# A change to a kernel

A Trainium2 kernel in Tile. Each change is traced through the code before it is run; then its result is given, and at the end why.

## The inputs

From the reference program:

~~~python
D_MODEL = 1024
BATCH = 1
SEQ = 512
DEPTH = 1
N_META = 16
EPS = 1e-6
DA_HEADS = 4
DA_HEAD_DIM = 64
DA_V_DIM = 2 * DA_HEAD_DIM
DA_WIDTH = DA_HEADS * DA_V_DIM
ROPE_THETA = 500000.0
ROPE_DIM = DA_HEAD_DIM // 4
Q_BLOCK = 128
GLA_HEADS = 4
GLA_DK = 64
GLA_DV = 128
GLA_WIDTH = GLA_HEADS * GLA_DV
GLA_GATE_RANK = 16
GLA_TAU = 16.0
GLA_CHUNK = 64
MIX_WIDTH = DA_WIDTH + GLA_WIDTH
IN_SIZES = (DA_HEADS * 2 * DA_HEAD_DIM, DA_HEADS * 2 * DA_HEAD_DIM, DA_WIDTH, GLA_HEADS * GLA_DK, GLA_HEADS * GLA_DK, GLA_WIDTH, GLA_WIDTH, GLA_GATE_RANK, GLA_GATE_RANK)
IN_WIDTH = sum(IN_SIZES)
PEER_HEADS = 8
PEER_NKEYS = 128
PEER_EXPERTS = PEER_NKEYS * PEER_NKEYS
PEER_KEY_DIM = 128
PEER_TOPK = 16
PEER_BLOCK = 256
kernel_name = 'hymba_diffattn_gla_peer_encoder'
_drawn_inputs = setup_inputs
def setup_inputs(seed: int = 0) -> dict:
    key = jax.random.key(seed)
    ks = jax.random.split(key, 24)
    nrm = lambda k, shape, s: jax.random.normal(k, shape, jnp.float32) * s
    gain = lambda k, shape: 1.0 + 0.02 * jax.random.normal(k, shape, jnp.float32)
    return {
        'x': nrm(ks[0], (BATCH, SEQ, D_MODEL), 1.0),
        'meta_tokens': nrm(ks[1], (N_META, D_MODEL), 1.0),
        'ln1_w': gain(ks[2], (DEPTH, D_MODEL)),
        'w_in': nrm(ks[3], (DEPTH, D_MODEL, IN_WIDTH), D_MODEL ** -0.5),
        'da_lambda_q1': nrm(ks[4], (DEPTH, DA_HEAD_DIM), 0.1),
        'da_lambda_k1': nrm(ks[5], (DEPTH, DA_HEAD_DIM), 0.1),
        'da_lambda_q2': nrm(ks[6], (DEPTH, DA_HEAD_DIM), 0.1),
        'da_lambda_k2': nrm(ks[7], (DEPTH, DA_HEAD_DIM), 0.1),
        'da_subln_w': gain(ks[8], (DEPTH, DA_V_DIM)),
        'gla_gate_w2_f': nrm(ks[9], (DEPTH, GLA_GATE_RANK, GLA_HEADS * GLA_DK), GLA_GATE_RANK ** -0.5),
        'gla_gate_b_f': nrm(ks[10], (DEPTH, GLA_HEADS * GLA_DK), 0.1),
        'gla_gate_w2_b': nrm(ks[11], (DEPTH, GLA_GATE_RANK, GLA_HEADS * GLA_DK), GLA_GATE_RANK ** -0.5),
        'gla_gate_b_b': nrm(ks[12], (DEPTH, GLA_HEADS * GLA_DK), 0.1),
        'gla_norm_w': gain(ks[13], (DEPTH, GLA_DV)),
        'w_out': nrm(ks[14], (DEPTH, MIX_WIDTH, D_MODEL), MIX_WIDTH ** -0.5),
        'ln2_w': gain(ks[15], (DEPTH, D_MODEL)),
        'peer_w_q': nrm(ks[16], (DEPTH, D_MODEL, PEER_HEADS * 2 * PEER_KEY_DIM), D_MODEL ** -0.5),
        'peer_sub_keys': nrm(ks[17], (DEPTH, PEER_HEADS, 2, PEER_NKEYS, PEER_KEY_DIM), PEER_KEY_DIM ** -0.5),
        'peer_u': nrm(ks[18], (DEPTH, PEER_EXPERTS, D_MODEL), D_MODEL ** -0.5),
        'peer_v': nrm(ks[19], (DEPTH, PEER_EXPERTS, D_MODEL), PEER_HEADS ** -0.5),
        'final_norm_w': gain(ks[20], (D_MODEL,)),
    }
def setup_inputs(seed=0):
    import zlib
    import numpy as np
    out = dict(_drawn_inputs(seed))
    spreads = {}
    factors = {'da_subln_w': 31.382,
     'gla_gate_b_f': 2.972,
     'gla_gate_b_b': 3.164,
     'gla_norm_w': 44.652,
     'final_norm_w': 25.839,
     'ln2_w': 18.465}
    for name, (base, spread) in spreads.items():
        noise = np.random.default_rng([zlib.crc32(name.encode()), seed]).standard_normal(out[name].shape)
        drawn = base * np.exp(spread * noise) if base else spread * noise
        out[name] = jnp.asarray(drawn.astype(out[name].dtype))
    for name, factor in factors.items():
        out[name] = (out[name] * factor).astype(out[name].dtype)
    return out
~~~

## The kernel

This version passes the check below. Parts that the changes do not touch are left out, as marked.

~~~python
import math
from contextlib import ExitStack
import numpy as np
import concourse.bass as bass
import concourse.tile as tile
from concourse import mybir
F32 = mybir.dt.float32
F32R = mybir.dt.float32r
F16 = mybir.dt.float16
BF = mybir.dt.bfloat16
I32 = mybir.dt.int32
I16 = mybir.dt.int16
U32 = mybir.dt.uint32
AF = mybir.ActivationFunctionType
ALU = mybir.AluOpType
AX = mybir.AxisListType
SYNC = mybir.DependencyInfo(mybir.DependencyClass.Sync, mybir.DependencyReason.DATA)
PSUM = bass.MemoryType.PSUM
DRAM = bass.MemoryType.DRAM
P = 128
D = 1024
KD = D // P
T = 512
NT = T // P
NM = 16
TM = T + NM
EPS = 1e-6
H = 4
LAM0 = 0.2
PH = 8
NK = 128
TOPK = 16
NE = NK * NK
LEVELS = [64, 32, 16, 8, 4, 2, 1]
ND = T - P
GS = 2.0 ** 14
SB = 3
AHEAD = 2
LAG = 3
GP = 0
C1 = 3.0
WB = 3
WL = 1
SC = 4
TK = 1, 1, 1, 1
TG = 6
TQ = 4
GA = 4
NSTG = 2
ET = 4
RI = 100
VS = 4
VR = 5
VG = 6
RA = 0.4
RV = 0.5
RUV = 2.6
LA = 40
NCAND = 80
G1 = 11
W0 = 2
TCA = {'schedule_with_timeline_sim': True}
WS = 3
ATAG = 'apa'
BL = 32
OB = 8
TE = 4
DN = 3
DM = 4
PF = 3, 13, 2
PG = 33, 49, 1
PU = 100
def _emit(ctx, tc, I, out, dbg=None, stop=None):
    nc = tc.nc
    dbg = dbg or {}
    def dump(name, src):
        if name in dbg:
            nc.sync.dma_start(out=dbg[name], in_=src)
    cst = ctx.enter_context(tc.tile_pool(name="cst", bufs=1))
    stm = ctx.enter_context(tc.tile_pool(name="stm", bufs=3))
    big = ctx.enter_context(tc.tile_pool(name="big", bufs=1))
    drm = ctx.enter_context(tc.tile_pool(name="drm", bufs=1, space=DRAM))
    psum = {}
    def bank(shape=(P, 512), tag="a"):
        pool, bufs = psum[tag]
        return pool.tile(list(shape), F32, name="bank" + tag, tag="bank" + tag, bufs=bufs)
    def load_c(name, shape, dt=F32):
        t_ = cst.tile(list(shape), dt, name=name)
        nc.sync.dma_start(out=t_, in_=I[name])
        return t_
    def load_b(name, n):
        t_ = cst.tile([P, n], F32, name=name)
        nc.sync.dma_start(out=t_, in_=I[name].to_broadcast([P, n]))
        return t_
    def fetch(src):
        raw = stm.tile([P, 1024], F32, name="raw", tag="raw", bufs=3)
        nc.sync.dma_start(out=raw, in_=src)
        return raw
    def stream(src, bufs=SB, eng=None, raw=None):
        raw = fetch(src) if raw is None else raw
        hi = stm.tile([P, 1024], F32R, name="hi", tag="hi", bufs=bufs)
        nc.scalar.copy(hi, raw)
        lo = stm.tile([P, 1024], F32R, name="lo", tag="lo", bufs=bufs)
        (eng or nc.vector).tensor_sub(lo, raw, hi.bitcast(F32))
        return hi, lo
    plan, ready = [], []
    def nxt():
        while plan and len(ready) < AHEAD + 1:
            ready.append(stream(*plan.pop(0)))
        return ready.pop(0)
    def mm3(o, ah, al, bh, bl, start, stop):
        nc.tensor.matmul(o, lhsT=ah, rhs=bh, start=start, stop=False)
        nc.tensor.matmul(o, lhsT=ah, rhs=bl, start=False, stop=False)
        return nc.tensor.matmul(o, lhsT=al, rhs=bh, start=False, stop=stop)
    def split(hi, lo, src, eng=None):
        nc.scalar.copy(hi, src)
        (eng or nc.vector).tensor_sub(lo, src, hi.bitcast(F32))
    def rstd(dst, ss, n):
        nc.scalar.activation(dst, ss, AF.Ln, scale=1.0 / n, bias=eps[:dst.shape[0]])
        nc.scalar.activation(dst, dst, AF.Exp, scale=-0.5)
        nc.vector.tensor_scalar(ss, ss, 1.0 / n, EPS, op0=ALU.mult, op1=ALU.add)
        nc.vector.tensor_mul(ss, ss, dst)
        nc.vector.scalar_tensor_tensor(ss, ss, -0.5, dst, op0=ALU.mult, op1=ALU.mult)
        nc.vector.scalar_tensor_tensor(dst, ss, 1.5, dst, op0=ALU.add, op1=ALU.mult)
    nc.scalar.preload_act_table_set("natural_log_exp_and_others")
    ident = cst.tile([P, P], F32, name="ident")
    eps = cst.tile([P, 1], F32, name="eps")
    nc.vector.memset(eps, EPS)
    hn0 = cst.tile([P, D], F32, name="hn0")
    acc0 = cst.tile([P, D], F32, name="acc0")
    idx = cst.tile([P, NK], I32, name="idx")
    sact = cst.tile([P, NK], F32, name="sact")
    ln2 = cst.tile([P, KD], F32, name="ln2")
    io16 = cst.tile([P, TOPK], F32, name="io16")
    act_hi = big.tile([P, KD, TM], F32R, name="act_hi", tag="act_hi")
    act_lo = big.tile([P, KD, TM], F32R, name="act_lo", tag="act_lo")
    hT_d = drm.tile([P, KD, ND], F32, name="hT_d")
    W_d = drm.tile([P, ND // BL, NK, BL], F32, name="W_d")
    A_d = drm.tile([P, NK, ND], F32, name="A_d")
    front = ExitStack()
    psf = ctx.enter_context(tc.tile_pool(name="psf", bufs=1, space=PSUM))
    psum.update(a=(psf, 4), g=(psf, 2), p=(psf, 2))
    f1 = front.enter_context(tc.tile_pool(name="f1", bufs=1))
    f2 = front.enter_context(tc.tile_pool(name="f2", bufs=2))
    def te(name, shape, dt=F32):
        return f2.tile(list(shape), dt, name=name, tag="te", bufs=TE)
    def tg(name, shape, dt=F32):
        return f2.tile(list(shape), dt, name=name, tag="tg", bufs=TG)
    def tq(name, shape, dt=F32):
        return f2.tile(list(shape), dt, name=name, tag="tq", bufs=TQ)
    def fx(name, shape, tag, dt=F32):
        return f1.tile(list(shape), dt, name=name, tag=tag)
    def top16(a, ai, sc):
        nc.vector.max(a[:, 0:8], sc)
        nc.vector.max_index(ai[:, 0:8], a[:, 0:8], sc)
        nc.vector.match_replace(sc, a[:, 0:8], sc, -3.0e38)
        nc.vector.max(a[:, 8:16], sc)
        nc.vector.max_index(ai[:, 8:16], a[:, 8:16], sc)
    def topk2(q, sm, cand, tf, eq, zs):
        ts_ = tsv[:, q].rearrange("p t h c r -> p (t h) c r")
        ti_ = tiv[:, q].rearrange("p t h c r -> p (t h) c r")
# ... lines 162 to 176 left out
        nc.vector.tensor_reduce(zs, gate, axis=AX.X, op=ALU.add)
        nc.vector.reciprocal(zs, zs)
        def th(v):
            return v.rearrange("p (t h) r -> p t h r", h=2)
        def dst(j):
            return sel[:, j, :, 2 * q:2 * q + 2, :]
        nc.vector.tensor_mul(dst(0), th(gate), th(zs[:, :, None].to_broadcast([P, PH, TOPK])))
# ... lines 184 to 209 left out
    GB = 32
    def gather(src, hk):
        r = gat[0]()
        g = nc.gpsimd.indirect_dma_start(out=r, out_offset=None, in_=src,
                                         in_offset=bass.IndirectOffsetOnAxis(ap=idx[:, hk:hk + 1], axis=0))
        if len(anchors) > 2:
            tc.add_manual_dep(g.ins, anchors[-3], SYNC, reason="pace")
        return r
    pend = []
    lag = [LAG]
    def use():
        half, hk, r = pend.pop(0)
        if half:
            nc.vector.scalar_tensor_tensor(acc0, r, sact[:, hk:hk + 1], acc0, op0=ALU.mult, op1=ALU.add)
            return
        nc.vector.tensor_tensor_reduce(r, r, hn0, scale=1.0, scalar=0.0, op0=ALU.mult, op1=ALU.add,
                                       accum_out=sact[:, hk:hk + 1])
        if hk % GB == GB - 1:
            w = slice(hk + 1 - GB, hk + 1)
            nc.scalar.activation(sact[:, w], sact[:, w], AF.Gelu)
            nc.vector.tensor_mul(sact[:, w], sact[:, w], gate0.rearrange("p h r -> p (h r)")[:, w])
    def flush():
        while pend:
            use()
    def sparse():
        for half in range(2):
            for hk in range(NK):
                if len(pend) > lag[0]:
                    use()
                pend.append((half, hk, gather(I["uv"[half]], hk)))
                yield
        flush()
    plan += [(I["win_n"][c],) for c in (4, 5)] + [(I["win_z"],)] + [(I["win_t"][c],) for c in range(8, 12)]
    plan += [(I["win_n"][c],) for c in (8, 9, 0, 1, 2, 3)] + [(I["win_t"][c],) for c in range(8)]
    plan += [(I["win_n"][c],) for c in (6, 7, 10, 11)]
    plan += [(I["wo"][c],) for c in range(8)]
    plan += [(I["wq"][c],) for c in range(16)]
    plan[:] = [(p_[0], SB, nc.gpsimd if PF[0] <= i < PF[1] and i % PF[2] == 0 or PG[0] <= i < PG[1] and i % PG[2] == 0 else None) for i, p_ in enumerate(plan)]
    ln1 = f1.tile([P, KD], F32, name="ln1")
    xT = [te("xT", [P, 2, TM]) for _ in range(KD // 2)]
    first = []
    nc.sync.dma_start(out=xT[0], in_=I["xT"][:, 0:2, :])
    nc.sync.dma_start(out=ln1, in_=I["ln1"])
    for c in range(1, KD // 2):
        if c < 3:
            first.append(fetch(plan[c - 1][0]))
        nc.sync.dma_start(out=xT[c], in_=I["xT"][:, 2 * c:2 * c + 2, :])
    xin = [fx("xa", [P, 2, D], "mixa"), fx("xb", [P, 2, D], "mixb"), fx("xm", [P, D], "grs")]
    for c in range(2):
        nc.sync.dma_start(out=xin[c], in_=I["x"][2 * c * P:2 * c * P + 2 * P, :].rearrange("(t p) d -> p t d", p=P))
    nc.sync.dma_start(out=xin[2][:NM], in_=I["meta"])
    nc.sync.dma_start(out=ident, in_=I["ident"])
    rsn = f1.tile([P, NT + 1], F32, name="rsn")
    nrs = f1.tile([P, NT + 1], F32, name="nrs")
    rsb = f1.tile([P, TM], F32, name="rsb")
    ss = f1.tile([P, NT + 1], F32, name="ss")
    nc.vector.memset(ss, 1.0)
    for k in range(KD):
        xk = xT[k // 2][:, k % 2, :]
        nc.scalar.activation(act_hi[:, k, :], xk, AF.Copy, scale=ln1[:, k:k + 1])
        nc.vector.scalar_tensor_tensor(act_lo[:, k, :], xk, ln1[:, k:k + 1], act_hi[:, k, :].bitcast(F32),
                                       op0=ALU.mult, op1=ALU.subtract)
        if k % 4 == 0:
            ready.append(stream(*plan.pop(0), raw=first[k // 4]))
    for t in range(NT + 1):
        r = P if t < NT else NM
# ... lines 276 to 279 left out
    def row_scale():
# ... lines 281 to 283 left out
        dm = f2.tile([NM, NM], F32, name="dm")
# ... lines 285 to 289 left out
        nc.tensor.matmul(b[:, :NM], lhsT=ones[:NM, :P], rhs=dm, start=True, stop=True)
        nc.scalar.copy(rsb[:, T:], b[:, :NM])
        nc.gpsimd.tensor_mul(ropc, ropc, rsb)
        nc.gpsimd.tensor_mul(rops, rops, rsb)
    nc.sync.dma_start(out=ln2, in_=I["ln2"])
    nc.sync.dma_start(out=io16, in_=I["iota"][:, :TOPK].to_broadcast([P, TOPK]))
    ropc = fx("ropc", [P, TM], "ropc")
    nc.sync.dma_start(out=ropc, in_=I["ropc"])
    rops = fx("rops", [P, TM], "rops")
    nc.sync.dma_start(out=rops, in_=I["rops"])
    rot = f1.tile([P, P], F32, name="rot")
    nc.sync.dma_start(out=rot, in_=I["rot"])
    def gemm_t(m, meta):
        hi, lo = nxt()
        hi = hi.rearrange("p (k m) -> p k m", m=P)
        lo = lo.rearrange("p (k m) -> p k m", m=P)
        res = []
        for w in ((slice(0, TM // 2), slice(TM // 2, TM)) if meta else (slice(0, T),)):
            b = bank(tag="g")[:m, :w.stop - w.start]
            for k in range(KD):
                mm3(b, hi[:, k, :m], lo[:, k, :m], act_hi[:, k, w], act_lo[:, k, w], k == 0, k == KD - 1)
            res.append((w, b))
        return res
    def proj_rope(c, meta, name):
        n = TM if meta else T
        raw = tq("rraw", [P, TM])
        dst = f1.tile([P, n], F32, name=name)
        for w, b in gemm_t(P, meta):
            nc.scalar.copy(raw[:, w], b)
            br = bank(tag="p")[:, :w.stop - w.start]
            nc.tensor.matmul(br, lhsT=rot, rhs=raw[:, w], start=True, stop=True)
            nc.vector.tensor_mul(dst[:, w], br, rops[:, w])
        nc.gpsimd.tensor_mul(raw[:, :n], raw[:, :n], ropc[:, :n])
        nc.vector.tensor_add(dst, dst, raw[:, :n])
        return dst
    def proj_half(c0, n, evac):
        parts = [nxt() for c in range(2)]
        for t in range(n):
            r = P if t < NT else NM
            cols = slice(t * P, t * P + r)
            b = bank(tag="g")
            for k in range(KD):
                hi, lo = parts[k // 4]
                w = slice((k % 4) * 256, (k % 4) * 256 + 256)
                mm3(b[:r, :256], act_hi[:, k, cols], act_lo[:, k, cols], hi[:, w], lo[:, w], k == 0, k == KD - 1)
            evac(t, r, b[:r, :256])
    lam4 = fx("lam4", [P, 4, 64], "S0")
    nc.sync.dma_start(out=lam4.rearrange("p a b -> p (a b)"), in_=I["lam"].to_broadcast([P, 256]))
    lsum = f1.tile([P, 2], F32, name="lsum")
# ... lines 339 to 343 left out
    nlam = f1.tile([P, 1], F32, name="nlam")
    nc.vector.tensor_sub(nlam, lsum[:, 1:2], lsum[:, 0:1])
    nc.vector.tensor_scalar(nlam, nlam, -LAM0, None, op0=ALU.add)
    subw = f1.tile([P, P], F32, name="subw")
    nc.sync.dma_start(out=subw, in_=I["subln"].to_broadcast([P, P]))
    nc.vector.tensor_scalar(subw, subw, 1.0 - LAM0, None, op0=ALU.mult)
    glan = f1.tile([P, P], F32, name="glan")
    nc.sync.dma_start(out=glan, in_=I["glan"].to_broadcast([P, P]))
    mixa = fx("mixa", [P, 4, T], "mixa")
    mixb = fx("mixb", [P, 4, T], "mixb")
    def attn_meta():
        smeta = f1.tile([P, 2, NT, H, NM], F32, name="smeta")
        mxm = f1.tile([P, 2, NT, H], F32, name="mxm")
        for c in range(2):
            rows = slice(64 * c, 64 * c + 64)
            b = bank(tag="p")
            for h in range(H):
                nc.tensor.matmul(b[2 * NM * h:2 * NM * (h + 1)], lhsT=kT[h][rows, T - NM:], rhs=qT[h][rows, :],
                                 start=True, stop=True)
            sT = tq("sT", [P, T])
            nc.scalar.copy(sT, b)
            b = bank((P, NT, H, 2 * NM), tag="p")
            for qt in range(NT):
                nc.tensor.transpose(out=b[:, qt].rearrange("p h m -> p (h m)"), in_=sT[:, qt * P:(qt + 1) * P],
                                    identity=ident)
            nc.scalar.copy(smeta[:, c], b[:, :, :, NM:])
        nc.vector.tensor_reduce(mxm, smeta, axis=AX.X, op=ALU.max)
        return smeta, mxm
    def attn_unit(qt, h, da, tag="a"):
        qc = slice(qt * P, (qt + 1) * P)
        s = [bank(tag=tag), bank(tag=tag)]
        sm = smeta[:, :, qt, h, :]
        for c in range(2):
            rows = slice(64 * c, 64 * c + 64)
            nc.tensor.matmul(s[c], lhsT=qT[h][rows, qc], rhs=kT[h][rows, :T], start=True, stop=True)
        mx = f2.tile([P, 2], F32, name="mx", bufs=4)
        for c in range(2):
            nc.vector.tensor_reduce(mx[:, c:c + 1], s[c], axis=AX.X, op=ALU.max)
        nb = f2.tile([P, 2], F32, name="nb", bufs=4)
        nc.vector.tensor_max(nb, mx, mxm[:, :, qt, h])
        nc.vector.tensor_scalar(nb, nb, -0.125, None, op0=ALU.mult)
        pr = te("pr", [P, 2, TM])
        z = f2.tile([P, 4], F32, name="zz", bufs=4)
        for c in range(2):
            nc.scalar.activation(pr[:, c, :T], s[c], AF.Exp, bias=nb[:, c:c + 1], scale=0.125,
                                 accum_out=z[:, c:c + 1])
            nc.scalar.activation(pr[:, c, T:], sm[:, c, :], AF.Exp, bias=nb[:, c:c + 1], scale=0.125,
                                 accum_out=z[:, 2 + c:3 + c])
        zt = f2.tile([P, 2], F32, name="zt", bufs=4)
        nc.vector.tensor_add(zt, z[:, 0:2], z[:, 2:4])
        rz = f2.tile([P, 2], F32, name="rz", bufs=4)
        nc.vector.reciprocal(rz, zt)
        sf = f2.tile([P, 1], F32, name="sf", bufs=4)
        nc.vector.scalar_tensor_tensor(sf, zt[:, 0:1], nlam, rz[:, 1:2], op0=ALU.mult, op1=ALU.mult)
        nc.vector.scalar_tensor_tensor(pr[:, 0, :], pr[:, 1, :], sf, pr[:, 0, :], op0=ALU.mult, op1=ALU.add)
        bt = s[0].rearrange("p (t n) -> p t n", n=P)
        btm = s[1][:, :P]
        bo = s[1][:, P:2 * P]
        for t in range(NT):
            nc.tensor.transpose(out=bt[:, t, :], in_=pr[:, 0, t * P:(t + 1) * P], identity=ident)
        nc.tensor.transpose(out=btm[:NM, :P], in_=pr[:, 0, T:], identity=ident)
        aT = tq("aT", [P, 4, P])
        aTm = f2.tile([NM, P], F32, name="aTm", bufs=3)
        nc.scalar.copy(aT, bt)
        nc.vector.tensor_copy(aTm, btm[:NM, :P])
        for t in range(NT + 1):
            nc.tensor.matmul(bo, lhsT=aT[:, t, :] if t < NT else aTm, rhs=vN[t][:P if t < NT else NM, h * P:(h + 1) * P],
                             start=(t == 0), stop=(t == NT))
        nc.scalar.activation(da[:, h, :], bo, AF.Copy, scale=rz[:, 0:1])
    def attn_fin(qt, da):
        ss = f2.tile([P, H], F32, name="ss4a")
        y = tq("dy", [P, H, P])
        for h in range(H):
            nc.vector.tensor_tensor_reduce(y[:, h, :], da[:, h, :], da[:, h, :], scale=1.0, scalar=0.0,
                                           op0=ALU.mult, op1=ALU.add, accum_out=ss[:, h:h + 1])
        rs = f2.tile([P, H], F32, name="rs4a")
        rstd(rs, ss, P)
        for h in range(H):
            nc.vector.scalar_tensor_tensor(y[:, h, :], da[:, h, :], rs[:, h:h + 1], subw, op0=ALU.mult, op1=ALU.mult)
        dump(f"da{qt}", y)
        b = bank((P, H, P), tag="g")
        for h in range(H):
            nc.tensor.transpose(out=b[:, h, :], in_=y[:, h, :], identity=ident)
        nc.scalar.copy(mixa[:, :, qt * P:(qt + 1) * P], b)
    w2 = tg("w2", [32, 512])
    nc.sync.dma_start(out=w2, in_=I["w2"])
    gb = f1.tile([P, 4], F32, name="gb")
    nc.sync.dma_start(out=gb, in_=I["gb"])
    msk = f1.tile([P, len(LEVELS), P], I16, name="msk")
    nc.sync.dma_start(out=msk, in_=I["msk"])
    ones = f1.tile([P, P + 1], F32, name="ones")
# ... lines 435 to 437 left out
        def ev(t, r, b):
            nc.scalar.activation(gv[:r, t, :], b, AF.Copy, scale=rsn[:r, t:t + 1])
# ... lines 440 to 457 left out
    zT = tg("zT", [32, TM])
    for w, b in gemm_t(32, True):
        nc.vector.tensor_mul(zT[:, w], b, rsb[:32, w])
    def proj_g(c, meta, scale, name):
        o = f1.tile([P, TM if meta else T], F32, name=name)
        for w, b in gemm_t(P, meta):
            nc.vector.scalar_tensor_tensor(o[:, w], b, scale, rsb[:, w], op0=ALU.mult, op1=ALU.mult)
        return o
    gk = [proj_g(8 + c, True, 1.0, f"gk{c}") for c in range(2)]
    gq = [proj_g(10 + c, False, 0.125, f"gq{c}") for c in range(2)]
    def proj_gr(pair):
        gr = fx(f"gr{pair}", [P, NT, 256], "grs")
        def ev(t, r, b):
            e = tq("sil", [P, 2, 256])
            nc.scalar.activation(e[:, 0], b, AF.Exp, scale=nrs[:, t:t + 1])
            nc.scalar.activation(e[:, 1], b, AF.Copy, scale=rsn[:, t:t + 1])
            nc.vector.tensor_scalar(e[:, 0], e[:, 0], 1.0, None, op0=ALU.add)
            nc.vector.reciprocal(e[:, 0], e[:, 0])
            nc.vector.tensor_mul(e[:, 1], e[:, 0], e[:, 1])
            nc.gpsimd.tensor_mul(gr[:, t, :].rearrange("p (h v) -> p h v", h=2),
                                 e[:, 1].rearrange("p (h v) -> p h v", h=2), glan[:, None, :].to_broadcast([P, 2, P]))
        proj_half(8 + 2 * pair, NT, ev)
        return gr
    def log_gate(dr, pair, n0, n1, garr):
        n = n1 - n0
        b = bank()
        nc.tensor.matmul(b[:, :n], lhsT=w2[:, dr * 256 + pair * P:dr * 256 + pair * P + P], rhs=zT[:, n0:n1],
                         start=True, stop=True)
        bias = gb[:, dr * 2 + pair:dr * 2 + pair + 1]
# ... lines 487 to 497 left out
    def gla_pair(pair):
        pre = []
        for dr in range(2):
            g = tg("garr", [P, 4, P + 1])
            log_gate(dr, pair, 0, T, g)
            pf = f1.tile([P, 4, P + 1], F32, name=f"pre{dr}")
# ... lines 504 to 507 left out
        gm = f2.tile([P, 1, NM + 1], F32, name="gm")
        log_gate(0, pair, T, TM, gm)
        Fm = f2.tile([P, NM + 1], F32, name="Fm")
# ... lines 511 to 513 left out
        AT = [fx(f"AT{hh}", [P, 4, P], f"AT{hh}") for hh in range(2)]
        def pairmm(q_, k_, hh):
            rows = slice(64 * hh, 64 * hh + 64)
            b = bank((P, 4, P))
            for c in range(4):
                cs = slice(c * P, (c + 1) * P)
                nc.tensor.matmul(b[:, c, :], lhsT=k_[rows, cs], rhs=q_[rows, cs], start=True, stop=True)
            return b
# ... lines 522 to 524 left out
        for li, s in enumerate(LEVELS):
            ef = te("ef", [P, 2, T])
            nb = P // (2 * s)
            E = ef[:, 0, :].rearrange("p (c b w s) -> p c b w s", c=4, b=nb, w=2)
# ... lines 529 to 548 left out
        gr = proj_gr(pair)
        yield
        qx, st = [], []
        for dr in range(2):
            A = pre[dr]
            ef = te("ef", [P, 2, T])
            E = ef[:, 0, :].rearrange("p (c w) -> p c w", c=4)
# ... lines 556 to 565 left out
            dt = f2.tile([P, 4], F32, name="dtot")
# ... lines 567 to 576 left out
            S = fx(f"S{dr}", [P, 4, P], f"S{dr}")
            if dr == 0:
                em = f2.tile([P, NM], F32, name="em")
# ... lines 580 to 584 left out
                kmn = f2.tile([NM, P], F32, name="kmn")
# ... lines 586 to 606 left out
        for hh in range(2):
# ... lines 608 to 620 left out
            ss = f2.tile([P, 4], F32, name="ss4")
# ... lines 622 to 624 left out
            rs = f2.tile([P, 4], F32, name="rs4")
            rstd(rs, ss, P)
            for c in range(4):
                nc.vector.scalar_tensor_tensor(y[:, c, :], go[:, c, :], rs[:, c:c + 1], gr[:, c, hc],
                                               op0=ALU.mult, op1=ALU.mult)
            dump(f"go{h}", y)
            b = bank((P, 4, P))
            for c in range(4):
                nc.tensor.transpose(out=b[:, c, :], in_=y[:, c, :], identity=ident)
            nc.scalar.copy(mixb[:, h, :], b.rearrange("p c n -> p (c n)"))
            yield
    for _ in gla_pair(0):
        pass
    vN = [f1.tile([P, 512], F32, name=f"vN{t}") for t in range(NT + 1)]
    for hf in range(2):
        def evv(t, r, b):
            nc.scalar.activation(vN[t][:r, hf * 256:hf * 256 + 256], b, AF.Copy, scale=rsn[:r, t:t + 1])
        proj_half(2 * hf, NT + 1, evv)
    kT = [proj_rope(c, True, f"kT{c}") for c in range(4)]
    qT = [proj_rope(4 + c, False, f"qT{c}") for c in range(4)]
    for h in range(H):
        dump(f"kT{h}", kT[h])
        dump(f"qT{h}", qT[h])
    for t in range(NT):
        dump(f"vN{t}", vN[t])
    smeta, mxm = attn_meta()
    gla1 = gla_pair(1)
    for _ in range(G1):
        next(gla1)
    ptag = ["gk0", "gk1", "gq0", "gq1", "AT0", "AT1", "S0", "S1"]
    mix_hi, mix_lo, hT, wos = [], [], [], []
    def wo_pass(c, ks):
        if c % 2 == 0:
            wos[:] = nxt()
        b = bank(tag="g")
        for j in range(4):
            w = slice(((c % 2) * 4 + j) * P, ((c % 2) * 4 + j + 1) * P)
            k = ks + j
            mm3(b, wos[0][:, w], wos[1][:, w], mix_hi[0][:, k, :], mix_lo[0][:, k, :], j == 0, j == 3)
        return b
    def wo_first(c):
        if c == 0:
            mix_hi.append(big.tile([P, KD, T], F32R, name="mix_hi", tag="act_hi"))
            mix_lo.append(big.tile([P, KD, T], F32R, name="mix_lo", tag="act_lo"))
            for k in range(4):
                split(mix_hi[0][:, 4 + k, :], mix_lo[0][:, 4 + k, :], mixb[:, k, :])
        xr = tq("xr", [P, T])
        nc.sync.dma_start(out=xr, in_=I["xT"][:, c, :T])
        b = wo_pass(c, 4)
        hc = fx(f"hT{c}", [P, T], ptag[c])
        nc.vector.tensor_add(hc, xr, b)
        hT.append(hc)
    da = None
    nw = 0
    for u in range(NT * H):
        if u % H == 0:
            da = tq("da", [P, H, P])
        attn_unit(u // H, u % H, da, ATAG[u % len(ATAG)])
        if u % H == H - 1:
            attn_fin(u // H, da)
        next(gla1, None)
        while nw < KD and u >= W0 + nw * WS:
            wo_first(nw)
            nw += 1
    for c in range(nw, KD):
        wo_first(c)
    for k in range(4):
        split(mix_hi[0][:, k, :], mix_lo[0][:, k, :], mixa[:, k, :])
    bs = bank()
    def wo_post(c, b):
        hc = hT[c]
        nc.vector.tensor_add(hc, hc, b)
        nc.sync.dma_start(out=hT_d[:, c, :], in_=hc[:, P:])
        sq = tq("sq", [P, T])
        nc.scalar.activation(sq, hc, AF.Square)
        nc.tensor.matmul(bs, lhsT=ones[:, :P], rhs=sq, start=(c == 0), stop=(c == KD - 1))
# ... lines 701 to 706 left out
    wo_post(*prev)
    def nat0(dst):
        for hf in range(2):
            b = bank((P, 4, P), tag="p")
            for k in range(4):
                nc.tensor.transpose(out=b[:, k, :], in_=hT[hf * 4 + k][:, :P], identity=ident)
            nc.scalar.copy(dst[:, hf * 512:hf * 512 + 512], b.rearrange("p k n -> p (k n)"))
# ... lines 714 to 718 left out
    hn_hi = big.tile([P, KD, T], F32R, name="hn_hi", tag="act_hi")
    hn_lo = big.tile([P, KD, T], F32R, name="hn_lo", tag="act_lo")
# ... lines 721 to 723 left out
    nat0(hn0)
    dump("hn0", hn0)
    front.close()
    if stop == "front":
        return
    w1 = ctx.enter_context(tc.tile_pool(name="w1", bufs=1))
    sel = w1.tile([P, 3, NT, PH, TOPK], F32, name="sel")
    gate0 = sel[:, 0, 0]
    w2p = ctx.enter_context(tc.tile_pool(name="w2p", bufs=2))
    mid = ExitStack()
    tk1 = mid.enter_context(tc.tile_pool(name="tk1", bufs=1))
    tk2 = mid.enter_context(tc.tile_pool(name="tk2", bufs=2))
    qst = ExitStack()
    qs = qst.enter_context(tc.tile_pool(name="qs", bufs=1))
    keys = qs.tile([P, 2 * PH, NK], F32, name="keys")
    nc.sync.dma_start(out=keys, in_=I["keys"])
    tsv = tk1.tile([P, PH // 2, NT, 2, 2, TOPK], F32, name="tsv")
    tiv = tk1.tile([P, PH // 2, NT, 2, 2, TOPK], U32, name="tiv")
    gat = [lambda: tk1.tile([P, D], F32, name="gat", tag="gat", bufs=GA)]
    def topk2w(q):
        def sm(name, dt=F32):
            return tk2.tile([P, PH, TOPK], dt, name="sm_" + name)
        return topk2(q, sm, tk2.tile([P, PH, NCAND], F32, name="cand"), tk2.tile([P, PH, 2, TOPK], BF, name="tf"),
                     tk1.tile([P, PH, TOPK, TOPK], BF, name="eq", tag="gat", bufs=GA), tk2.tile([P, PH], F32, name="zs"))
    tks = []
    for hp in range(2 * PH):
        q, hc = hp // 4, hp % 4
        hi, lo = nxt()
        hi = hi.rearrange("p (k m) -> p k m", m=P)
        lo = lo.rearrange("p (k m) -> p k m", m=P)
# ... lines 754 to 756 left out
        pq = qs.tile([P, T], F32, name="pq", bufs=2)
# ... lines 758 to 761 left out
        sc = qs.tile([P, NT, NK], F32, name="sc", bufs=SC)
# ... lines 763 to 767 left out
        for _ in range(TK[hc]):
# ... lines 769 to 771 left out
    wk = mid.enter_context(tc.tile_pool(name="wk", bufs=1))
    wk2 = mid.enter_context(tc.tile_pool(name="wk2", bufs=2))
    ioh = wk.tile([P, NK, 4], F16, name="ioh")
    iof = wk.tile([P, NK], F32, name="iof")
# ... lines 776 to 778 left out
    def residual(c2):
        hr = vp.tile([P, 2, ND], F32, name="hr", tag="vraw", bufs=VR)
        nc.sync.dma_start(out=hr, in_=hT_d[:, 2 * c2:2 * c2 + 2, :])
        for cc in range(2):
            c = 2 * c2 + cc
            for t in range(NT - 1):
                nc.tensor.matmul(vacc[t][c // 4][:, (c % 4) * P:(c % 4 + 1) * P], lhsT=hr[:, cc, t * P:(t + 1) * P],
                                 rhs=ident, start=False, stop=False, skip_group_check=True)
    def wbuild():
# ... lines 788 to 795 left out
        def prep(t, m0):
            if m0 == 0:
# ... lines 798 to 800 left out
                gT = wk2.tile([P, P], F32, name="gT")
                nc.scalar.activation(gT, tr[:, 0, :], AF.Copy, scale=GS)
                iT = wk2.tile([P, 2, P], F16, name="iT")
                nc.scalar.copy(iT, tr[:, 1:3, :])
                gh = wk2.tile([P, P], F16, name="gh")
                nc.vector.tensor_copy(gh, gT)
                gl = wk2.tile([P, P], F16, name="gl")
# ... lines 808 to 811 left out
            def tok(v):
                return v[:, m0:m0 + OB].rearrange("p (g q) -> p g q", q=4)[:, :, None, :].to_broadcast(sh)
            o12 = wk.tile([P, 2] + sh[1:], F16, name="o12", bufs=WB)
            for j in range(2):
                nc.vector.tensor_tensor(o12[:, j], tok(iT[:, j]), ioh[:, None, :, :].to_broadcast(sh), op=ALU.is_equal)
            ol = wk.tile(sh, F16, name="ol", bufs=WB)
            nc.vector.tensor_mul(ol, o12[:, 0], tok(gl))
            od = wk.tile(sh, F16, name="od", bufs=WB)
# ... lines 820 to 828 left out
        for n, (t, m0) in enumerate(steps):
# ... lines 830 to 833 left out
            if q0 == 0:
                stg = wk.tile([P, NK, BL], F32, name="stg", bufs=NSTG)
# ... lines 836 to 846 left out
    U, V = {}, {}
    gelus = []
    def u_split(i):
        if i < NK and i not in U:
            U[i] = stream(I["uT"][i], eng=nc.gpsimd if i < LA and i % PU != PU - 1 else None)
    def v_split(i):
        if i < NK and i not in V:
            raw = vp.tile([P, 1024], F32, name="vraw", tag="vraw", bufs=VR)
            nc.sync.dma_start(out=raw, in_=I["v"][i * P:(i + 1) * P, :])
            vhl = vp.tile([P, 2, 1024], F32R, name="vhl", bufs=3)
            V[i] = vhl[:, 0, :], vhl[:, 1, :]
            split(V[i][0], V[i][1], raw)
    def u_tile(i, spill):
# ... lines 860 to 868 left out
        act = w1.tile([P, ND], F32, name="act", bufs=3)
# ... lines 870 to 873 left out
    WI = 4
    vacc = []
    def v_tile(i, act, wt):
        gs_ = w2p.tile([P, ND], F32, name="gs_", tag="p2k", bufs=4)
        nc.vector.tensor_mul(gs_.rearrange("p (b n) -> p b n", n=BL), act.rearrange("p (b n) -> p b n", n=BL), wt)
        gh_ = w2p.tile([P, ND], F32R, name="gh_")
        gl_ = w2p.tile([P, ND], F32R, name="gl_")
# ... lines 881 to 894 left out
    def pull(n):
        credit[0] += n
        while credit[0] >= 1.0:
            credit[0] -= 1.0
            next(sp, None)
    def v_init():
        flush()
        mid.close()
        vp_ = ctx.enter_context(tc.tile_pool(name="vp", bufs=1))
        gat[0] = lambda: vp_.tile([P, D], F32, name="gat", tag="gat", bufs=VG)
        lag[0] = VG - 1
        vacc.extend([bank(tag="aap"[t]) for _ in range(2)] for t in range(NT - 1))
        return vp_
    WA = {}
    def w_load(b):
        if b * WI < NK and b not in WA:
            wa = vp.tile([P, 2, WI, ND], F32, name="wa", bufs=3)
            wt = wa[:, 0].rearrange("p w n -> p (w n)").rearrange("p (b w n) -> p b w n", w=WI, n=BL)
            nc.sync.dma_start(out=wt, in_=W_d[:, :, b * WI:b * WI + WI, :])
            if b * WI < LA:
                nc.sync.dma_start(out=wa[:, 1], in_=A_d[:, b * WI:b * WI + WI, :])
            WA[b] = wt, wa[:, 1]
# ... lines 917 to 954 left out
    for _ in sp:
        pass
    fnw = vp.tile([P, D], F32, name="fnw", tag="gat", bufs=VG)
    nc.sync.dma_start(out=fnw, in_=I["fnw"].to_broadcast([P, D]))
    def finish(t, src):
        o = vp.tile([P, D], F32, name="fo", tag="gat", bufs=VG)
        ss = w2p.tile([P, 2], F32, name="fss")
        for j, s_ in enumerate(src):
            nc.scalar.activation(o[:, j * 512:j * 512 + 512], s_, AF.Square, accum_out=ss[:, j:j + 1])
        rs = w2p.tile([P, 1], F32, name="frs")
        nc.vector.tensor_add(ss[:, 0:1], ss[:, 0:1], ss[:, 1:2])
        rstd(rs, ss[:, 0:1], D)
        for j, s_ in enumerate(src):
            w = slice(j * 512, j * 512 + 512)
            nc.vector.scalar_tensor_tensor(o[:, w], s_, rs, fnw[:, w], op0=ALU.mult, op1=ALU.mult)
        nc.sync.dma_start(out=out[t * P:(t + 1) * P, :], in_=o)
    pre = nc.scalar.preload_act_table_set("natural_log_exp_and_others")
    tc.add_manual_dep(pre.ins, gelus[-1], SYNC, reason="table")
# ... lines 973 to 975 left out
def _lay(inp):
# ... lines 977 to 979 left out
    def tcols(c0, n=P):
        return w[:, c0:c0 + n].reshape(KD, P, n).transpose(1, 0, 2)
# ... lines 982 to 1009 left out
    wo = a["w_out"][0]
# ... lines 1011 to 1016 left out
    o["u"] = u
    o["uT"] = u.reshape(NK, NK, KD, P).transpose(0, 3, 2, 1).reshape(NK, P, 1024)
    o["v"] = a["peer_v"][0]
    pos = np.concatenate([np.arange(NM, TM), np.arange(NM)]).astype(f)
    inv = np.power(f(500000.0), -np.arange(0, 16, 2, dtype=f) / f(16)).astype(f)
    ang = (pos[:, None] * inv[None, :]).astype(f)
    cs, sn = np.cos(ang).astype(f), np.sin(ang).astype(f)
    rc, rs = np.ones((P, TM), f), np.zeros((P, TM), f)
    rot = np.zeros((P, P), f)
    for c in range(2):
        for j in range(8):
            d0 = 64 * c + j
            rc[d0] = rc[d0 + 8] = cs[:, j]
            rs[d0] = rs[d0 + 8] = sn[:, j]
            rot[d0 + 8, d0] = -1.0
            rot[d0, d0 + 8] = 1.0
    o["ropc"], o["rops"], o["rot"] = rc, rs, rot
    m = np.zeros((P, len(LEVELS), P), np.int16)
    ii = np.arange(P)
    for li, s in enumerate(LEVELS):
        same = (ii[:, None] // (2 * s)) == (ii[None, :] // (2 * s))
        diff = (ii[:, None] // s) != (ii[None, :] // s)
        m[:, li, :] = same & diff
    o["msk"] = m
    o["ident"] = np.eye(P, dtype=f)
    o["iota"] = np.arange(NK, dtype=f).reshape(1, NK)
    return {k: np.ascontiguousarray(v) for k, v in o.items()}
def kernel(**inputs):
    import concourse.bacc as bacc
    from concourse.bass_utils import run_bass_kernel_spmd
    arrays = _lay(inputs)
    nc = bacc.Bacc("TRN2", target_bir_lowering=False, num_devices=1)
    I = {k: nc.dram_tensor(k, v.shape, mybir.dt.from_np(v.dtype), kind="ExternalInput").ap() for k, v in arrays.items()}
    out = nc.dram_tensor("out", (T, D), F32, kind="ExternalOutput").ap()
    with tile.TileContext(nc, **TCA) as tc, ExitStack() as ctx:
        _emit(ctx, tc, I, out)
    r = run_bass_kernel_spmd(nc, [arrays], core_ids=[0])
    return r.results[0]["out"].reshape(1, T, D)
~~~

## The check

Each version is built for the chip and then run in the instruction-level simulator with its race detector on. The run must end, and the outputs must be finite and agree with the reference within bounds. A version can fail by a data race, a semaphore race, a deadlock, NaN or inf, wrong values, a read of memory that it has not written, or a refusal by the build. The simulator fills memory that was never written with NaN and refuses most reads of bytes that still belong to an earlier tile. Tile gives a tile its slot at its first write; tiles of one tag take their slots in the order in which the code first writes them, while other ready work may be reordered; a deadlock over slots is found when the kernel is built.

## Change 1, to the kernel above

~~~diff
--- before.py
+++ after.py
@@ -57,14 +57,12 @@
 RUV = 2.6
 LA = 40
 NCAND = 80
-G1 = 11
-W0 = 2
 TCA = {'schedule_with_timeline_sim': True}
-WS = 3
+ORDER = 'vkqggkqggggvggugugugug' 'ukuquu' 'ukuquwuw' 'uwuwuwuw'
 ATAG = 'apa'
 BL = 32
 OB = 8
-TE = 4
+TE = 3
 DN = 3
 DM = 4
 PF = 3, 13, 2
@@ -128,8 +126,6 @@
     nc.vector.memset(eps, EPS)
     hn0 = cst.tile([P, D], F32, name="hn0")
     acc0 = cst.tile([P, D], F32, name="acc0")
-    idx = cst.tile([P, NK], I32, name="idx")
-    sact = cst.tile([P, NK], F32, name="sact")
     ln2 = cst.tile([P, KD], F32, name="ln2")
     io16 = cst.tile([P, TOPK], F32, name="io16")
     act_hi = big.tile([P, KD, TM], F32R, name="act_hi", tag="act_hi")
@@ -240,9 +236,20 @@
                 yield
         flush()
     plan += [(I["win_n"][c],) for c in (4, 5)] + [(I["win_z"],)] + [(I["win_t"][c],) for c in range(8, 12)]
-    plan += [(I["win_n"][c],) for c in (8, 9, 0, 1, 2, 3)] + [(I["win_t"][c],) for c in range(8)]
-    plan += [(I["win_n"][c],) for c in (6, 7, 10, 11)]
-    plan += [(I["wo"][c],) for c in range(8)]
+    plan += [(I["win_n"][c],) for c in (8, 9)]
+    cnt = dict.fromkeys("vkqguw", 0)
+    for step in ORDER + "w" * (KD - ORDER.count("w")):
+        n = cnt[step]
+        cnt[step] += 1
+        if step == "v":
+            plan += [(I["win_n"][c],) for c in (2 * n, 2 * n + 1)]
+        elif step in "kq":
+            plan += [(I["win_t"][n + 4 * "kq".index(step)],)]
+        elif step == "g" and n == 7:
+            plan += [(I["win_n"][c],) for c in (6, 7, 10, 11)]
+        elif step == "w" and n % 2 == 0:
+            plan += [(I["wo"][n // 2],)]
+    plan += [(I["wo"][c],) for c in range(4, 8)]
     plan += [(I["wq"][c],) for c in range(16)]
     plan[:] = [(p_[0], SB, nc.gpsimd if PF[0] <= i < PF[1] and i % PF[2] == 0 or PG[0] <= i < PG[1] and i % PG[2] == 0 else None) for i, p_ in enumerate(plan)]
     ln1 = f1.tile([P, KD], F32, name="ln1")
@@ -261,7 +268,7 @@
     nc.sync.dma_start(out=ident, in_=I["ident"])
     rsn = f1.tile([P, NT + 1], F32, name="rsn")
     nrs = f1.tile([P, NT + 1], F32, name="nrs")
-    rsb = f1.tile([P, TM], F32, name="rsb")
+    rsb = fx("rsb", [P, TM], "rr1")
     ss = f1.tile([P, NT + 1], F32, name="ss")
     nc.vector.memset(ss, 1.0)
     for k in range(KD):
@@ -297,8 +304,8 @@
     nc.sync.dma_start(out=ropc, in_=I["ropc"])
     rops = fx("rops", [P, TM], "rops")
     nc.sync.dma_start(out=rops, in_=I["rops"])
-    rot = f1.tile([P, P], F32, name="rot")
-    nc.sync.dma_start(out=rot, in_=I["rot"])
+    rrs = [fx("rr0", [P, TM], "rr0")]
+    nc.gpsimd.memset(rrs[0], 0.0)
     def gemm_t(m, meta):
         hi, lo = nxt()
         hi = hi.rearrange("p (k m) -> p k m", m=P)
@@ -310,18 +317,27 @@
                 mm3(b, hi[:, k, :m], lo[:, k, :m], act_hi[:, k, w], act_lo[:, k, w], k == 0, k == KD - 1)
             res.append((w, b))
         return res
-    def proj_rope(c, meta, name):
+    def proj_rope(c, meta):
         n = TM if meta else T
         raw = tq("rraw", [P, TM])
-        dst = f1.tile([P, n], F32, name=name)
+        dst = tq("rdst", [P, TM])
         for w, b in gemm_t(P, meta):
             nc.scalar.copy(raw[:, w], b)
-            br = bank(tag="p")[:, :w.stop - w.start]
-            nc.tensor.matmul(br, lhsT=rot, rhs=raw[:, w], start=True, stop=True)
-            nc.vector.tensor_mul(dst[:, w], br, rops[:, w])
+        rr = rrs[c % 2]
+        for d in range(0, P, 64):
+            nc.sync.dma_start(out=rr[d:d + 8, :n], in_=raw[d + 8:d + 16, :n])
+            nc.sync.dma_start(out=rr[d + 8:d + 16, :n], in_=raw[d:d + 8, :n])
+        nc.vector.tensor_mul(dst[:, :n], rr[:, :n], rops[:, :n])
         nc.gpsimd.tensor_mul(raw[:, :n], raw[:, :n], ropc[:, :n])
-        nc.vector.tensor_add(dst, dst, raw[:, :n])
-        return dst
+        nc.vector.tensor_add(dst[:, :n], dst[:, :n], raw[:, :n])
+        st_ = [f2.tile([P, T], F32R, name=f"st{'qk'[meta]}{j}") for j in range(2)]
+        lo = f2.tile([P, T], F32R, name="stl") if meta else tq("sql", [P, T], F32R)
+        for j in range(2):
+            r, x = slice(64 * j, 64 * j + 64), slice(64 - 64 * j, 128 - 64 * j)
+            nc.scalar.copy(st_[j][r], dst[r, :T])
+            nc.gpsimd.tensor_sub(lo[r], dst[r, :T], st_[j][r].bitcast(F32))
+            nc.sync.dma_start(out=st_[j][x].bitcast(F32), in_=(st_[j] if meta else lo)[r].bitcast(F32))
+        return dst, st_, lo
     def proj_half(c0, n, evac):
         parts = [nxt() for c in range(2)]
         for t in range(n):
@@ -351,36 +367,42 @@
     nc.sync.dma_start(out=glan, in_=I["glan"].to_broadcast([P, P]))
     mixa = fx("mixa", [P, 4, T], "mixa")
     mixb = fx("mixb", [P, 4, T], "mixb")
-    def attn_meta():
-        smeta = f1.tile([P, 2, NT, H, NM], F32, name="smeta")
-        mxm = f1.tile([P, 2, NT, H], F32, name="mxm")
+    smeta = f1.tile([P, H, NT, 2, NM], F32, name="smeta")
+    mxm = f1.tile([P, H, NT, 2], F32, name="mxm")
+    def proj_k(h):
+        dst, ks, kl = proj_rope(h, True)
+        kb = f2.tile([P, 2 * NM], F32, name="kb")
+        nc.gpsimd.memset(kb, 0.0)
         for c in range(2):
-            rows = slice(64 * c, 64 * c + 64)
-            b = bank(tag="p")
-            for h in range(H):
-                nc.tensor.matmul(b[2 * NM * h:2 * NM * (h + 1)], lhsT=kT[h][rows, T - NM:], rhs=qT[h][rows, :],
-                                 start=True, stop=True)
-            sT = tq("sT", [P, T])
-            nc.scalar.copy(sT, b)
-            b = bank((P, NT, H, 2 * NM), tag="p")
-            for qt in range(NT):
-                nc.tensor.transpose(out=b[:, qt].rearrange("p h m -> p (h m)"), in_=sT[:, qt * P:(qt + 1) * P],
-                                    identity=ident)
-            nc.scalar.copy(smeta[:, c], b[:, :, :, NM:])
-        nc.vector.tensor_reduce(mxm, smeta, axis=AX.X, op=ALU.max)
-        return smeta, mxm
+            nc.gpsimd.tensor_copy(kb[64 * c:64 * c + 64, c * NM:c * NM + NM], dst[64 * c:64 * c + 64, T:])
+        return ks, kl, kb
+    def proj_q(h, kb):
+        dst, qs_, _ = proj_rope(4 + h, False)
+        b = bank(tag="p")
+        nc.tensor.matmul(b[:2 * NM], lhsT=kb, rhs=dst[:, :T], start=True, stop=True)
+        sT = tq("sT", [2 * NM, T])
+        nc.scalar.copy(sT, b[:2 * NM])
+        b = bank((P, NT, 2, NM), tag="p")
+        for t in range(NT):
+            nc.tensor.transpose(out=b[:, t].rearrange("p c m -> p (c m)"), in_=sT[:, t * P:(t + 1) * P],
+                                identity=ident[:2 * NM, :2 * NM])
+        nc.scalar.copy(smeta[:, h], b)
+        nc.vector.tensor_reduce(mxm[:, h], smeta[:, h], axis=AX.X, op=ALU.max)
+        return qs_
     def attn_unit(qt, h, da, tag="a"):
         qc = slice(qt * P, (qt + 1) * P)
         s = [bank(tag=tag), bank(tag=tag)]
-        sm = smeta[:, :, qt, h, :]
+        sm = smeta[:, h, qt]
+        qs_, ks, kl = qkv[h]
         for c in range(2):
             rows = slice(64 * c, 64 * c + 64)
-            nc.tensor.matmul(s[c], lhsT=qT[h][rows, qc], rhs=kT[h][rows, :T], start=True, stop=True)
+            nc.tensor.matmul(s[c], lhsT=qs_[c][rows, qc], rhs=kl[rows, :], start=True, stop=False)
+            nc.tensor.matmul(s[c], lhsT=qs_[c][:, qc], rhs=ks[c], start=False, stop=True)
         mx = f2.tile([P, 2], F32, name="mx", bufs=4)
         for c in range(2):
             nc.vector.tensor_reduce(mx[:, c:c + 1], s[c], axis=AX.X, op=ALU.max)
         nb = f2.tile([P, 2], F32, name="nb", bufs=4)
-        nc.vector.tensor_max(nb, mx, mxm[:, :, qt, h])
+        nc.vector.tensor_max(nb, mx, mxm[:, h, qt])
         nc.vector.tensor_scalar(nb, nb, -0.125, None, op0=ALU.mult)
         pr = te("pr", [P, 2, TM])
         z = f2.tile([P, 4], F32, name="zz", bufs=4)
@@ -403,28 +425,27 @@
             nc.tensor.transpose(out=bt[:, t, :], in_=pr[:, 0, t * P:(t + 1) * P], identity=ident)
         nc.tensor.transpose(out=btm[:NM, :P], in_=pr[:, 0, T:], identity=ident)
         aT = tq("aT", [P, 4, P])
-        aTm = f2.tile([NM, P], F32, name="aTm", bufs=3)
+        aTm = f2.tile([NM, P], F32, name="aTm", bufs=2)
         nc.scalar.copy(aT, bt)
         nc.vector.tensor_copy(aTm, btm[:NM, :P])
         for t in range(NT + 1):
             nc.tensor.matmul(bo, lhsT=aT[:, t, :] if t < NT else aTm, rhs=vN[t][:P if t < NT else NM, h * P:(h + 1) * P],
                              start=(t == 0), stop=(t == NT))
-        nc.scalar.activation(da[:, h, :], bo, AF.Copy, scale=rz[:, 0:1])
-    def attn_fin(qt, da):
-        ss = f2.tile([P, H], F32, name="ss4a")
-        y = tq("dy", [P, H, P])
-        for h in range(H):
-            nc.vector.tensor_tensor_reduce(y[:, h, :], da[:, h, :], da[:, h, :], scale=1.0, scalar=0.0,
-                                           op0=ALU.mult, op1=ALU.add, accum_out=ss[:, h:h + 1])
-        rs = f2.tile([P, H], F32, name="rs4a")
+        nc.scalar.activation(da[:, qt, :], bo, AF.Copy, scale=rz[:, 0:1])
+    def attn_fin(h, da):
+        ss = f2.tile([P, NT], F32, name="ss4a")
+        y = tq("dy", [P, NT, P])
+        for t in range(NT):
+            nc.vector.tensor_tensor_reduce(y[:, t, :], da[:, t, :], da[:, t, :], scale=1.0, scalar=0.0,
+                                           op0=ALU.mult, op1=ALU.add, accum_out=ss[:, t:t + 1])
+        rs = f2.tile([P, NT], F32, name="rs4a")
         rstd(rs, ss, P)
-        for h in range(H):
-            nc.vector.scalar_tensor_tensor(y[:, h, :], da[:, h, :], rs[:, h:h + 1], subw, op0=ALU.mult, op1=ALU.mult)
-        dump(f"da{qt}", y)
-        b = bank((P, H, P), tag="g")
-        for h in range(H):
-            nc.tensor.transpose(out=b[:, h, :], in_=y[:, h, :], identity=ident)
-        nc.scalar.copy(mixa[:, :, qt * P:(qt + 1) * P], b)
+        for t in range(NT):
+            nc.vector.scalar_tensor_tensor(y[:, t, :], da[:, t, :], rs[:, t:t + 1], subw, op0=ALU.mult, op1=ALU.mult)
+        b = bank((P, NT, P), tag="g")
+        for t in range(NT):
+            nc.tensor.transpose(out=b[:, t, :], in_=y[:, t, :], identity=ident)
+        nc.scalar.copy(mixa[:, h, :], b.rearrange("p t n -> p (t n)"))
     w2 = tg("w2", [32, 512])
     nc.sync.dma_start(out=w2, in_=I["w2"])
     gb = f1.tile([P, 4], F32, name="gb")
@@ -465,14 +486,20 @@
         return o
     gk = [proj_g(8 + c, True, 1.0, f"gk{c}") for c in range(2)]
     gq = [proj_g(10 + c, False, 0.125, f"gq{c}") for c in range(2)]
+    rrs.append(fx("rr1", [P, TM], "rr1"))
+    nc.gpsimd.memset(rrs[1], 0.0)
     def proj_gr(pair):
         gr = fx(f"gr{pair}", [P, NT, 256], "grs")
         def ev(t, r, b):
             e = tq("sil", [P, 2, 256])
             nc.scalar.activation(e[:, 0], b, AF.Exp, scale=nrs[:, t:t + 1])
-            nc.scalar.activation(e[:, 1], b, AF.Copy, scale=rsn[:, t:t + 1])
-            nc.vector.tensor_scalar(e[:, 0], e[:, 0], 1.0, None, op0=ALU.add)
-            nc.vector.reciprocal(e[:, 0], e[:, 0])
+            nc.scalar.activation(e[:, 1], b, AF.Copy, scale=nrs[:, t:t + 1])
+            y = gr[:, t, :]
+            nc.scalar.activation(y, e[:, 0], AF.Ln, bias=1.0)
+            nc.scalar.activation(y, y, AF.Exp, scale=-1.0)
+            nc.vector.tensor_scalar(e[:, 0], e[:, 0], 1.0, 1.0e30, op0=ALU.add, op1=ALU.min)
+            nc.vector.tensor_mul(e[:, 0], e[:, 0], y)
+            nc.vector.scalar_tensor_tensor(e[:, 0], e[:, 0], -2.0, y, op0=ALU.add, op1=ALU.mult)
             nc.vector.tensor_mul(e[:, 1], e[:, 0], e[:, 1])
             nc.gpsimd.tensor_mul(gr[:, t, :].rearrange("p (h v) -> p h v", h=2),
                                  e[:, 1].rearrange("p (h v) -> p h v", h=2), glan[:, None, :].to_broadcast([P, 2, P]))
@@ -636,21 +663,11 @@
     for _ in gla_pair(0):
         pass
     vN = [f1.tile([P, 512], F32, name=f"vN{t}") for t in range(NT + 1)]
-    for hf in range(2):
+    def proj_v(hf):
         def evv(t, r, b):
             nc.scalar.activation(vN[t][:r, hf * 256:hf * 256 + 256], b, AF.Copy, scale=rsn[:r, t:t + 1])
         proj_half(2 * hf, NT + 1, evv)
-    kT = [proj_rope(c, True, f"kT{c}") for c in range(4)]
-    qT = [proj_rope(4 + c, False, f"qT{c}") for c in range(4)]
-    for h in range(H):
-        dump(f"kT{h}", kT[h])
-        dump(f"qT{h}", qT[h])
-    for t in range(NT):
-        dump(f"vN{t}", vN[t])
-    smeta, mxm = attn_meta()
     gla1 = gla_pair(1)
-    for _ in range(G1):
-        next(gla1)
     ptag = ["gk0", "gk1", "gq0", "gq1", "AT0", "AT1", "S0", "S1"]
     mix_hi, mix_lo, hT, wos = [], [], [], []
     def wo_pass(c, ks):
@@ -674,19 +691,29 @@
         hc = fx(f"hT{c}", [P, T], ptag[c])
         nc.vector.tensor_add(hc, xr, b)
         hT.append(hc)
-    da = None
-    nw = 0
-    for u in range(NT * H):
-        if u % H == 0:
-            da = tq("da", [P, H, P])
-        attn_unit(u // H, u % H, da, ATAG[u % len(ATAG)])
-        if u % H == H - 1:
-            attn_fin(u // H, da)
-        next(gla1, None)
-        while nw < KD and u >= W0 + nw * WS:
-            wo_first(nw)
-            nw += 1
-    for c in range(nw, KD):
+    qkv, kps, da = [], [], None
+    cnt = dict.fromkeys("vkqguw", 0)
+    for step in ORDER:
+        n = cnt[step]
+        cnt[step] += 1
+        if step == "v":
+            proj_v(n)
+        elif step == "k":
+            kps.append(proj_k(n))
+        elif step == "q":
+            ks, kl, kb = kps[n]
+            qkv.append((proj_q(n, kb), ks, kl))
+        elif step == "g":
+            next(gla1)
+        elif step == "w":
+            wo_first(n)
+        else:
+            if n % NT == 0:
+                da = f2.tile([P, NT, P], F32, name="da")
+            attn_unit(n % NT, n // NT, da, ATAG[n % len(ATAG)])
+            if n % NT == NT - 1:
+                attn_fin(n // NT, da)
+    for c in range(cnt["w"], KD):
         wo_first(c)
     for k in range(4):
         split(mix_hi[0][:, k, :], mix_lo[0][:, k, :], mixa[:, k, :])
@@ -729,6 +756,8 @@
     w1 = ctx.enter_context(tc.tile_pool(name="w1", bufs=1))
     sel = w1.tile([P, 3, NT, PH, TOPK], F32, name="sel")
     gate0 = sel[:, 0, 0]
+    idx = w1.tile([P, NK], I32, name="idx")
+    sact = w1.tile([P, NK], F32, name="sact")
     w2p = ctx.enter_context(tc.tile_pool(name="w2p", bufs=2))
     mid = ExitStack()
     tk1 = mid.enter_context(tc.tile_pool(name="tk1", bufs=1))
@@ -1022,15 +1051,12 @@
     ang = (pos[:, None] * inv[None, :]).astype(f)
     cs, sn = np.cos(ang).astype(f), np.sin(ang).astype(f)
     rc, rs = np.ones((P, TM), f), np.zeros((P, TM), f)
-    rot = np.zeros((P, P), f)
     for c in range(2):
         for j in range(8):
             d0 = 64 * c + j
             rc[d0] = rc[d0 + 8] = cs[:, j]
-            rs[d0] = rs[d0 + 8] = sn[:, j]
-            rot[d0 + 8, d0] = -1.0
-            rot[d0, d0 + 8] = 1.0
-    o["ropc"], o["rops"], o["rot"] = rc, rs, rot
+            rs[d0], rs[d0 + 8] = -sn[:, j], sn[:, j]
+    o["ropc"], o["rops"] = rc, rs
     m = np.zeros((P, len(LEVELS), P), np.int16)
     ii = np.arange(P)
     for li, s in enumerate(LEVELS):
~~~

### Trace

1. Hunks in order.
 - Constants: `G1`, `W0`, `WS` go, `ORDER` arrives, `TE` goes 4 to 3.
 - `idx` and `sact` move from `cst` to `w1`.
 - `plan` is built from `ORDER`.
 - `rsb` gets tag `rr1`; `rot` goes; `rrs[0]` (tag `rr0`) is zeroed.
 - `proj_rope`: row swap by DMA, F32R tiles `stq*`, `stk*`, `stl`, `sql`.
 - `attn_meta` becomes `proj_k`/`proj_q`, with `kb` and a re-ordered `smeta`/`mxm`.
 - `attn_unit`: two F32R matmuls per bank; `aTm` bufs 3 to 2; `da` is indexed by token tile.
 - `attn_fin` runs per head and writes `mixa[:, h, :]`.
 - `rrs[1]` takes tag `rr1`; `proj_gr` uses Ln/Exp and one Newton step.
 - The main loop walks `ORDER`.
 - `_lay`: `rot` goes, the sign moves into `rs`.

2. `ORDER` by hand: v0 k0 q0 g0 g1 k1 q1 g2..g5 v1 g6 g7 u0 g8 u1 g9 u2 g10 u3 g11, then u4 k2 u5 q2 u6 u7, then u8 k3 u9 q3 u10 w0 u11 w1, then u12 w2 u13 w3 u14 w4 u15 w5. Counts: v 2, k 4, q 4, g 12, u 16, w 6. The tail loop `for c in range(cnt["w"], KD)` adds w6 and w7.

3. Does `plan` match consumption? The plan loop appends two `win_n` per v, one `win_t` per k or q (`n + 4` for q), four `win_n` at the eighth g, and `wo[n // 2]` at even w up to n=6. Consumption is `proj_half` two, `gemm_t` one, `wo_pass` one on even c. `wo[4..7]` follow for the second pass. v0 takes chunks 0,1 and v1 takes 2,3. One unprinted link is that `gla_pair(1)` takes chunks 6, 7, 10, 11 in its eighth segment. `gr = proj_gr(pair)` stands after the seven-trip `LEVELS` loop, which fits, but the yields and `proj_gv` call are in left-out lines.

4. Are there 12 yields? `next(gla1)` has no default, so an eleven-yield generator would raise at g11. The old loop proves at least 11 (`G1 = 11`). Printed yields are one after `proj_gr` and two from `for hh`; level and `dr` yields are left out. Seven levels and two `dr` would give 12. All g precede w0, so `mixb` and tags `gk*`, `AT*`, `S*` are then free, if 12 is the total. This rests on unseen lines.

5. `TE` = 3 with four `xT` tiles: is there a cycle? `xT[3]`'s DMA needs `xT[0]` back. Its readers are the k=0 and k=1 `activation` and `scalar_tensor_tensor`, which need `xT[0]` and `ln1`, both issued earlier on the sync queue. Nothing printed reads `xT` later, and `wo_first` reloads from `I["xT"]`. The slot returns. Later, `attn_unit` holds one `pr`, leaving two slots for `ef`; what `qx` retains is not printed.

6. `rsb` and `rrs[1]` share one slot. Printed readers of `rsb` are `row_scale`, the `zT` loop and `proj_g`. The last `proj_g` precedes `rrs.append(...)` in the code, so the memset waits for them and no printed later line reads `rsb`.

7. Rope swap. `rr[0:8] = raw[8:16]`, `rr[8:16] = raw[0:8]`, likewise at 64. New `rs[d0] = -sn`, `rs[d0+8] = sn`. Row 0 gives -raw[8]·sn, which was the product with `rot[d0+8, d0] = -1`. Row 8 gives raw[0]·sn. The other rows of `rr` were zeroed over all 528 columns, and `rops` is zero there, so no NaN enters. The in-place `raw` multiply on GpSimd overwrites bytes that the DMAs read, and Tile orders that write after those reads from the tile's access history. The second use of the same `rr` is a tracked write after `tensor_mul`. For q only 512 columns are touched and only 512 read.

8. Operand packing. For j=0, r is 0:64 and x is 64:128; for j=1 they swap. `stq0` is [q0 hi; q0 lo], `stq1` is [q1 lo; q1 hi]; `stk` repeats its own hi. `kl[rows]` is the k lo part. So `qs_[c][rows]·kl[rows]` is hi·lo, and the full 128-row product is hi·hi + lo·hi. That is the usual three-term split, with each of the 128 rows written before use.

9. Is the DMA legal? The Trainium skill's DMA page says a cast needs GpSimd and that a float32r destination always casts; both ends are `.bitcast(F32)`, so this is a plain copy on sync. The bits copied were already written through F32R outputs. Whether the builder demands that every writer of an F32R matmul operand be typed F32R is not shown; this stays as a risk.

10. The bank sees a 64-row matmul, then a 128-row one. Could row tiles collide? The Trainium skill's PSUM page names different row tiles of one tiling mode. The second matmul spans the whole array, thus includes the first's rows and is not a sibling tile; matmuls also start and complete in program order. `start=True` comes first over the whole [128, 512] output, and the second adds. No collision follows.

11. Meta scores. `kb` is zeroed, then block c takes rows 64c and columns 16c. `kb.T @ dst` gives 32 rows × 512, so `sT` is [32, 512]. Each transpose reads [32, 128] with `ident[:32, :32]` and writes [128, 32]. `smeta[:, h, qt]` is [P, 2, 16] and `mxm[:, h, qt]` is [P, 2], as used. `q` follows `ident`'s load and its own `k`.

12. Slots of two: `stk*`, `stl`, `stq*`, `kb`. k2 reuses head 0's slots, last read at u3; k2 comes after u4. q2 comes after u5. k3 reuses head 1's, last read at u7, and comes after u8. q3 comes after u9. Head 2's first unit u8 follows q2; head 3's u12 follows q3. No tile is asked for ahead of its predecessor's last reader.

13. Tag `tq`, four slots: `raw`, `rdst`, `sql`, `sT` in one q step, first written in that order; `raw` ends at the add. `da` has left the tag. The `a`, `p` and `g` banks are each drained by a following read.

14. Silu: e0 = exp(-x), e1 = -x, y ≈ 1/(1+e0). Then ((1+e0)y - 2)y = -r, times -x gives x·r. `min 1e30` guards the product. `gr`'s earlier tenant under `grs` is finished. The float `bias=1.0` is a plain value, and its support is not printed.

15. `attn_fin`: each transpose puts token tile t at columns 128t, so `mixa[:, h, :]` holds [dv, token], as before. u3, u7, u11, u15 close the heads before the `split` of `mixa`. w0 re-uses `act_hi` after q3, its last reader.

16. Space in bytes. Gone: kT 8448, qT 8192, rot 512, te 4224, aTm 512, idx and sact 1024 (they return in `w1` after `front.close()`), together 22912. New: rr0 2112, four st tags 16384, stl 4096, kb 256, da 4096, together 26944. Net growth is 4032. A printed-line estimate (`cst` 8804, `stm` 36864, `big` 33792, `f1` about 70500 with `gv` guessed at 5120, `f2` about 62100) comes to about 212100 of about 212800 bytes (about 208 KiB). It seems to fit narrowly, but hidden tiles and padding keep the total open.

17. `idx` and `sact` are now bound after `front.close()`; `gather` and `use` read them only when called. No printed earlier use exists.

18. Weighing: no data fault, cycle or unwritten read appears in printed lines. The riskiest new access is the DMA into half of each `stq*` and `stk*` tile, closed by the matching bitcasts and tracked reads. Remaining doubts are a refusal by the build (space, or an F32R producer check) and the hidden yield count. The forecast is a pass.

Verdict before the run: it passes the check (chance of passing: 75 in 100).

### Result

The version passed the check.

## Why change 1 passed

A near version deadlocked:

~~~text
DeadlockException: Deadlock detected!
Tile mix_hi_2639 (needed by I-2641, InstTensorCopy from kernel.py::114) is waiting for a slot of tag 'act_hi' of pool 'big' (bufs=1); all of that tag's slots are held by act_hi_74.
Tile hi_2676 (needed by I-2677, InstTensorCopy from kernel.py::100) is waiting for a slot of tag 'hi' (without tag= or offset=, a tile's tag is its name) of pool 'stm' (bufs=3); all of that tag's slots are held by hi_2006, hi_2523, hi_2653.
[cut]
~~~

From that version to this one:

~~~diff
--- before.py
+++ after.py
@@ -59,5 +59,5 @@
 NCAND = 80
 TCA = {'schedule_with_timeline_sim': True}
-ORDER = 'vkqggkqggggvggugugugug' 'ukuwquwu' 'ukuwquwu' 'uwuwuwu'
+ORDER = 'vkqggkqggggvggugugugug' 'ukuquu' 'ukuquwuw' 'uwuwuwuw'
 ATAG = 'apa'
 BL = 32
~~~

The likeliest break was the slot handover between `act_hi` and `mix_hi`. Both carry tag `act_hi` in pool `big`, which has `bufs=1`. `wo_first(0)` first writes `mix_hi` in `split`, so that write must wait until every `act_hi` reader is done. Those readers include `mm3` in `gemm_t`, run by each k and q step.

In the passing `ORDER`, `'ukuquu' 'ukuquwuw'` puts w0 after q3, the last printed `act_hi` reader.

The near `ORDER` had `'ukuwquwu' 'ukuwquwu'`: w0 stood before q2, k3 and q3. The message shows exactly that handover: `mix_hi_2639`, needed by an `InstTensorCopy`, waits for the slot held by `act_hi_74`. It also shows `hi_2676` waiting while `hi_2006`, `hi_2523` and `hi_2653` hold all three `hi` slots. The closing link is likely this: w0's bank and q2's bank share tag `g`, whose tiles are first written in code order, so the matmuls of q2, which must read `act_hi` before its release, come behind those of w0, which wait on `mix_hi`. The message names no consumer of the `hi` holders.

The deciding rule, that same-tag tiles are first written in code order and get the slot then, comes from the check's statement; the message confirms the wait. The build found the deadlock, so no program reached a chip.

The trace in hindsight. Step 15 decided it: "w0 re-uses `act_hi` after q3, its last reader", resting on step 2's walk of `ORDER`, whose counts (v 2, k 4, q 4, g 12, u 16, w 6) recount correctly. Step 16's 22912, 26944 and 4032 bytes also recount. Steps 3 and 4 rested on left-out `gla_pair` lines, and step 16's total used a guessed `gv`. The pass settles for the check the open doubts on yields, space, the F32R producer and `bias=1.0`; it settles nothing about a chip.

To carry over. When a schedule string re-orders steps in Tile, check that the step first writing a tile into a one-slot tag (here w0, `mix_hi`) comes after every step that reads the old tile (here, among others, the k and q projections reading `act_hi`).
